# A change to a kernel

A Trainium2 kernel in Tile. Each change is traced through the code before it is run; then its result is given, and at the end why.

## The inputs

From the reference program:

~~~python
D_MODEL = 1024
BATCH = 1
SEQ = 512
DEPTH = 1
MEM_LEN = 256
A_HEADS = 8
A_HEAD_DIM = 64
A_WIDTH = A_HEADS * A_HEAD_DIM
MOBA_BLOCK = 256
MOBA_TOPK = 3
Q_BLOCK = 128
G_HEADS = 4
G_WIDTH = D_MODEL - A_WIDTH
G_HEAD_V = G_WIDTH // G_HEADS
G_KEY_WIDTH = G_WIDTH // 2
G_HEAD_K = G_KEY_WIDTH // G_HEADS
G_GATE_RANK = 16
G_GATE_NORM = 16.0
G_CHUNK = 64
MIX_WIDTH = A_WIDTH + G_WIDTH
IN_SPLITS = (A_WIDTH, A_WIDTH, A_WIDTH, G_KEY_WIDTH, G_KEY_WIDTH, G_WIDTH, G_GATE_RANK, G_WIDTH)
IN_COLS = 3 * A_WIDTH + 2 * G_KEY_WIDTH + G_WIDTH + G_GATE_RANK + G_WIDTH
X_HEADS = 4
X_HEAD_DIM = D_MODEL // X_HEADS
D_FF = 4 * D_MODEL
RP_BUCKETS = 32
RP_MAX_DIST = 128
EPS = 1e-6
kernel_name = "hybrid_moba_gla_xattn_block"
_drawn_inputs = setup_inputs
def setup_inputs(seed: int = 0) -> dict:
    key = jax.random.key(seed)
    ks = jax.random.split(key, 20)
    def nrm(k, shape, scale):
        return jax.random.normal(k, shape, jnp.float32) * scale
    def gain(k, shape):
        return 1.0 + 0.05 * jax.random.normal(k, shape, jnp.float32)
    L = DEPTH
    return {
        "x": nrm(ks[0], (BATCH, SEQ, D_MODEL), 1.0),
        "mem": nrm(ks[1], (BATCH, MEM_LEN, D_MODEL), 1.0),
        "rp_table": nrm(ks[2], (RP_BUCKETS, A_HEADS), 0.5),
        "norm_mix": gain(ks[3], (L, D_MODEL)),
        "w_in": nrm(ks[4], (L, D_MODEL, IN_COLS), D_MODEL ** -0.5),
        "w_gate_up": nrm(ks[5], (L, G_GATE_RANK, G_KEY_WIDTH), G_GATE_RANK ** -0.5),
        "b_gate": nrm(ks[6], (L, G_KEY_WIDTH), 0.1),
        "g_norm": gain(ks[7], (L, G_HEAD_V)),
        "w_out": nrm(ks[8], (L, MIX_WIDTH, D_MODEL), MIX_WIDTH ** -0.5),
        "norm_xattn": gain(ks[9], (L, D_MODEL)),
        "norm_mem": gain(ks[10], (L, D_MODEL)),
        "w_xq": nrm(ks[11], (L, D_MODEL, D_MODEL), D_MODEL ** -0.5),
        "w_xkv": nrm(ks[12], (L, D_MODEL, 2 * D_MODEL), D_MODEL ** -0.5),
        "w_xo": nrm(ks[13], (L, D_MODEL, D_MODEL), D_MODEL ** -0.5),
        "norm_mlp": gain(ks[14], (L, D_MODEL)),
        "w_up": nrm(ks[15], (L, D_MODEL, D_FF), D_MODEL ** -0.5),
        "w_down": nrm(ks[16], (L, D_FF, D_MODEL), D_FF ** -0.5),
        "norm_final": gain(ks[17], (D_MODEL,)),
    }
def setup_inputs(seed=0):
    import zlib
    import numpy as np
    out = dict(_drawn_inputs(seed))
    spreads = {}
    factors = {'b_gate': 2.946, 'norm_xattn': 8.0, 'norm_mem': 7.622, 'norm_mlp': 6.148}
    for name, (base, spread) in spreads.items():
        noise = np.random.default_rng([zlib.crc32(name.encode()), seed]).standard_normal(out[name].shape)
        drawn = base * np.exp(spread * noise) if base else spread * noise
        out[name] = __import__('jax').numpy.asarray(drawn.astype(out[name].dtype))
    for name, factor in factors.items():
        out[name] = (out[name] * factor).astype(out[name].dtype)
    return out
~~~

## The kernel

This version passes the check below. Parts that the changes do not touch are left out, as marked.

~~~python
import math
from contextlib import ExitStack
import concourse.bass as bass
import concourse.tile as tile
from concourse import mybir
from concourse.masks import make_identity
from concourse._compat import with_exitstack
F16 = mybir.dt.float16
F32 = mybir.dt.float32
I32 = mybir.dt.int32
AF = mybir.ActivationFunctionType
ALU = mybir.AluOpType
AX = mybir.AxisListType
P = 128
T = 512
M = 256
KT = 8
EPS = 1e-6
NEG = -1e30
SW = 64.0
SA = 16.0
SP = 4096.0
SH = 1.0 / 16
NDIST = 384
LOOK = 3
LOOK_MLP = 5
LOOK_MEM = 6
UP = (
# ... lines 29 to 35 left out
):
    nc = tc.nc
    PE, ACT, DVE, POOL = nc.tensor, nc.scalar, nc.vector, nc.gpsimd
    PSUM = bass.MemoryType.PSUM
    ctx.enter_context(tc.manual_schedule(engines={mybir.EngineType.PE}))
    ACT.preload_act_table_set("natural_log_exp_and_others")
    pc = ctx.enter_context(tc.tile_pool(name="pc", bufs=1))
    pw = ctx.enter_context(tc.tile_pool(name="pw", bufs=1))
    pa = ctx.enter_context(tc.tile_pool(name="pa", bufs=8))
    pst = ctx.enter_context(tc.tile_pool(name="pst", bufs=2))
    psum = ctx.enter_context(tc.tile_pool(name="psum", bufs=1, space=PSUM))
    pdr = ctx.enter_context(tc.tile_pool(name="pdr", bufs=1, space=bass.MemoryType.DRAM))
    def bank(tag, bufs, name):
        return psum.tile([P, 512], F32, tag=tag, bufs=bufs, name=name)
    def gbank(name):
        return bank("pg", 3, name)
    def sbank(name):
        return bank("ps", 5, name)
    csb = pc.tile([P, 352], F32, name="csb")
    mks = [csb[:, 32 * i:32 * i + 32] for i in range(3)]
    wgu = csb[:, 96:352]
    gsb = pc.tile([P, 48], F32, name="gsb")
    nc.sync.dma_start(gsb, gains)
    ones = pc.tile([P, P], F32, name="ones")
    POOL.memset(ones, 1.0)
    ident = pc.tile([P, P], F32, name="ident")
    make_identity(nc, ident)
    one_c = ones[:, 0:1]
    eps_c = pc.tile([P, 1], F32, name="eps_c")
    POOL.memset(eps_c, EPS)
    gneg = pc.tile([P, 48], F32, name="gneg")
    DVE.tensor_scalar(gneg, gsb, -0.5, None, op0=ALU.mult)
    G_MIX, G_X, G_MEM, G_MLP, G_FIN, G_BG, G_GN = 0, 8, 16, 24, 32, 40, 42
    class Weights:
        def __init__(self):
            self.order = []
            self.done = 0
            self.tiles = {}
        def add(self, key, src, width=1024):
            self.order.append((key, src, width))
        def stage(self, width=1024):
            return pw.tile([P, width], F32, tag="wst", bufs=5, name=f"wst{self.done}")
        def load(self, src, width=1024):
            stg = self.stage(width)
            nc.sync.dma_start(stg, src)
            return stg
        def pieces(self, n):
# ... lines 83 to 85 left out
            wt = pw.tile([P, 2, width], F16, tag="whl", bufs=10, name=f"whl{self.done}")
# ... lines 87 to 95 left out
        def ahead(self, upto):
            while self.done < min(upto, len(self.order)):
                key, src, _ = self.order[self.done]
                if key[0] == "mem":
                    self.done += 1
                    src(self.load)
                    continue
                for _ in self.pieces(1):
                    pass
        def get(self, key, look=LOOK):
            pos = next(i for i, o in enumerate(self.order) if o[0] == key) if key not in self.tiles else self.tiles[key][0]
            self.ahead(pos + 1 + look)
            return self.tiles[key][1]
        def add_unit(self, m, j):
            a = {}
            def plain(r, c):
                def f():
                    a[r, c] = self.load(w_down[4 * (m + 4 * (r - 1)) + j + 2 * (c - 1)])
                    return a[r, c]
                return f
            def s3():
                a[2, 1] = plain(2, 1)()
                DVE.tensor_tensor(a[1, 1], a[1, 1], a[2, 1], op=ALU.subtract)
                return a[1, 1]
            def s1():
                a[2, 2] = plain(2, 2)()
                DVE.tensor_tensor(a[2, 1], a[2, 1], a[2, 2], op=ALU.add)
                return a[2, 1]
            def s2():
                DVE.tensor_tensor(a[1, 1], a[2, 2], a[1, 1], op=ALU.subtract)
                return a[1, 1]
            def s4():
                DVE.tensor_tensor(a[1, 2], a[1, 2], a[1, 1], op=ALU.subtract)
                return a[1, 2]
# ... lines 130 to 134 left out
            def plain():
                a["x"] = self.load(w_up[f])
                return a["x"]
            def s3():
                a["y"] = self.load(w_up[f + 16])
                DVE.tensor_tensor(a["x"][:, x1], a["x"][:, x1], a["y"][:, x1], op=ALU.subtract)
                return a["x"][:, x1]
            def s1():
                DVE.tensor_tensor(a["y"][:, x1], a["y"][:, x1], a["y"][:, x2], op=ALU.add)
                return a["y"]
            def s24():
                DVE.tensor_tensor(a["x"][:, x1], a["y"][:, x2], a["x"][:, x1], op=ALU.subtract)
                DVE.tensor_tensor(a["x"][:, x2], a["x"][:, x2], a["x"][:, x1], op=ALU.subtract)
                return a["x"]
# ... lines 149 to 156 left out
    W = Weights()
# ... lines 158 to 176 left out
    for n in (3, 7, 9, 10, 11):
        W.add(("tt", n), w_tt[n])
    for nm, ap in (("out", w_out), ("xq", w_xq), ("xo", w_xo)):
        for n in range(8):
            W.add((nm, n), ap[n])
    for j in range(2):
        for g in UP[j]:
# ... lines 184 to 188 left out
        for m in range(4):
            W.add_unit(m, j)
    def gemm_steps(ps, key, act, c0=0, c1=T, kts=range(8), start=True, stop=True, base=0, look=LOOK, **kw):
        wt = W.get(key, look).rearrange("p s (k c) -> p s k c", k=8)
        kts = list(kts)
        for i, kt in enumerate(kts):
            a = act[base + kt]
            st, sp = start and i == 0, stop and i == len(kts) - 1
            PE.matmul(ps, wt[:, 0, kt, :], a[:, 0, c0:c1], start=st, stop=False, **kw)
            PE.matmul(ps, wt[:, 0, kt, :], a[:, 1, c0:c1], start=False, stop=False, **kw)
            PE.matmul(ps, wt[:, 1, kt, :], a[:, 0, c0:c1], start=False, stop=sp, **kw)
            yield
    def gemm(*a, **k):
        for _ in gemm_steps(*a, **k):
            pass
    def gemm_tok_steps(ps, keys, act, t0, look=LOOK):
        ws = [W.get(k, look).rearrange("p s (k c) -> p s k c", k=2) for k in keys]
        for kt in range(8):
            w = ws[kt // 2]
            a = act[kt]
            st, sp = kt == 0, kt == 7
            PE.matmul(ps, a[:, 0, t0:t0 + P], w[:, 0, kt % 2, :], start=st, stop=False)
            PE.matmul(ps, a[:, 0, t0:t0 + P], w[:, 1, kt % 2, :], start=False, stop=False)
            PE.matmul(ps, a[:, 1, t0:t0 + P], w[:, 0, kt % 2, :], start=False, stop=sp)
            yield
    class Fill:
        def __init__(self):
            self.q = []
        def add(self, *gens):
            self.q.extend(gens)
        def __call__(self, n):
            while n > 0 and self.q:
                try:
                    next(self.q[0])
                    n -= 1
                except StopIteration:
                    self.q.pop(0)
        def until(self, left):
            while len(self.q) > left:
                self(1)
        def drain(self):
            self(1 << 30)
    fill = Fill()
    def split(dst_h, dst_l, src, scale):
        ACT.activation(dst_h, src, AF.Copy, scale=scale)
        DVE.scalar_tensor_tensor(dst_l, src, scale, dst_h, op0=ALU.mult, op1=ALU.subtract)
    def rstd_neg2(ssq, n, dim, nm, out=None):
        y = pst.tile([P, 512], F32, tag="ny", bufs=1, name=f"y{nm}")[:, :n]
        w = pst.tile([P, 512], F32, tag="nw", bufs=2, name=f"w{nm}")[:, :n]
        ACT.activation(w, ssq, AF.Ln, scale=1.0 / dim)
        ACT.activation(y, w, AF.Exp, scale=-0.5)
        ACT.activation(w, y, AF.Square)
        DVE.scalar_tensor_tensor(w, ssq, 1.0 / dim, w, op0=ALU.mult, op1=ALU.mult)
        o = w if out is None else out
        DVE.scalar_tensor_tensor(o, w, 3.0, y, op0=ALU.subtract, op1=ALU.mult)
        return o
    rstds = {}
    def norm_steps(xs, n, gcol, dst, c0, ssq, nm, inplace=False, keep=None):
        w = rstds[nm] = rstd_neg2(ssq, n, 1024, nm)
        for kt in range(8):
            y = xs[kt] if inplace else keep[kt] if keep else pst.tile([P, 256], F32, tag="yn", bufs=4, name=f"yn{nm}_{kt}")
            DVE.scalar_tensor_tensor(y, xs[kt], gneg[:, gcol + kt:gcol + kt + 1], w, op0=ALU.mult, op1=ALU.mult)
            split(dst[kt][:, 0, c0:c0 + n], dst[kt][:, 1, c0:c0 + n], y, SA)
            yield
    def norm_split(*a, **k):
        for _ in norm_steps(*a, **k):
            pass
    class SumSq:
        def __init__(self, acc, name):
            self.acc, self.n, self.name, self.i = acc, acc.shape[1], name, 0
        def add(self, src, eng=None):
            def square(dst):
                if eng is None:
                    ACT.activation(dst, src, AF.Square)
                else:
                    eng.tensor_tensor(dst, src, src, op=ALU.mult)
            if self.i == 0:
                square(self.acc)
            else:
                sq = pst.tile([P, 512], F32, tag="sq", bufs=2, name=f"sq{self.name}_{self.i}")[:, :self.n]
                square(sq)
                E = POOL if self.name[0] == "f" else DVE
                if self.i == 1:
                    E.tensor_scalar(self.acc, self.acc, 1024 * EPS / P, None, op0=ALU.add)
                E.tensor_tensor(self.acc, self.acc, sq, op=ALU.add)
            self.i += 1
        def total(self, last=None, between=None):
            ps = sbank(f"ssq{self.name}")[:, :self.n]
            PE.matmul(ps, ones, self.acc, start=True, stop=last is None)
            if last is not None:
                if between is not None:
                    between()
                sq = pst.tile([P, 512], F32, tag="sq", bufs=2, name=f"sq{self.name}_l")[:, :self.n]
                DVE.tensor_tensor(sq, last, last, op=ALU.mult)
                PE.matmul(ps, ones, sq, start=False, stop=True)
            return ps
    def sums(name, *parts):
        acc = pst.tile([P, 512], F32, tag="acc", bufs=1, name=f"acc{name}")
        return [SumSq(acc[:, a:b], f"{name}{a}") for a, b in parts]
    HALVES = ((0, T // 2), (T // 2, T))
    sx = ExitStack()
    px = sx.enter_context(tc.tile_pool(name="px", bufs=1, side="right"))
    kx = [px.tile([P, 2, M], F16, name=f"kx{n}") for n in range(8)]
    vx = [px.tile([P, 2, 1024], F16, name=f"vx{n}") for n in range(2)]
    sm = ExitStack()
    pm = sm.enter_context(tc.tile_pool(name="pm", bufs=1, side="right"))
    mixf = [pm.tile([P, T], F32, name=f"mix{n}") for n in range(8)]
    mix = [m.bitcast(F16).rearrange("p (s t) -> p s t", s=2) for m in mixf]
    s1 = ExitStack()
    p1 = s1.enter_context(tc.tile_pool(name="p1", bufs=1))
    SX = 4.0
    IX = -0.5 / (SW * SX)
    act0 = [pa.tile([P, 2, T], F16, tag="act", name=f"act0_{k}") for k in range(8)]
    wx = p1.tile([P, T], F32, name="wx")
    wxt = pc.tile([P, 4], F32, name="wxt")
    gx = pc.tile([P, 8], F32, name="gx")
    DVE.tensor_scalar(gx, gsb[:, G_MIX:G_MIX + 8], SX, None, op0=ALU.mult)
    s2 = ExitStack()
    pg = s2.enter_context(tc.tile_pool(name="pgla", bufs=1, reuse_waits="tile"))
    def tmp(nm):
        return p1.tile([P, T], F32, tag="yx", bufs=3, name=nm)
    warm = tmp("warm").bitcast(F16)[:, :T]
    DVE.memset(warm, 0.0)
    psw = gbank("warm")
    for _ in range(10):
        PE.matmul(psw, warm[:, 0:P], warm, start=True, stop=True)
    gq, gk, vg, va = {}, {}, [None] * 4, [None] * 4
    xf = [p1.tile([P, T], F32, tag="qk" if k < 6 else "va", bufs=6 if k < 6 else 4, name=f"xf{k}") for k in range(8)]
    accs = [pst.tile([P, 512], F32, tag=t, bufs=n, name=f"accx{i}") for i, (t, n) in enumerate((("acc", 1), ("nw", 2)))]
    gps = [(sbank if i < 3 else gbank)(f"g{i}") for i in range(4)]
    for j in range(4):
        for i, _ in enumerate(W.pieces(2)):
            k = 2 * j + i
            nc.sync.dma_start(xf[k], x_t[:, k, :])
            ACT.activation(act0[k][:, 0, :], xf[k], AF.Copy, scale=gx[:, k:k + 1])
            DVE.scalar_tensor_tensor(act0[k][:, 1, :], xf[k], gx[:, k:k + 1], act0[k][:, 0, :], op0=ALU.mult, op1=ALU.subtract)
            acc = accs[k // 4]
            sq = acc if k % 4 == 0 else pst.tile([P, 512], F32, tag="sq", bufs=2, name=f"sqx{k}")
            ACT.activation(sq, xf[k], AF.Square)
            if k == 0:
                POOL.tensor_scalar(acc, acc, 1024 * EPS / P, None, op0=ALU.add)
            elif k % 4:
                DVE.tensor_tensor(acc, acc, sq, op=ALU.add)
    nc.sync.dma_start(csb, consts)
    for j in range(4):
        w = W.tiles["gqk", j][1].rearrange("p s (k n c) -> p s k n c", k=2, n=4)
        for i in range(2):
            x = act0[2 * j + i]
            for n, ps in enumerate(gps):
                for a, b in ((0, 0), (0, 1), (1, 0)):
                    PE.matmul(ps, w[:, a, i, n, :], x[:, b, :], start=(j == 0 and i == 0 and a == 0 and b == 0),
                              stop=(j == 3 and i == 1 and a == 1), skip_group_check=True)
            if (j, i) == (3, 0):
                tot = sbank("ssx")
                for m, acc in enumerate(accs):
                    PE.matmul(tot, ones, acc, start=m == 0, stop=m == 1)
                rstd_neg2(tot, T, 1024, "x", wx)
    W.ahead(7)
    def evict(dst, ps, scale):
        DVE.scalar_tensor_tensor(dst, ps, scale * IX, wx, op0=ALU.mult, op1=ALU.mult)
    for n, ps in enumerate(gps):
        t = (gq, gk)[n % 2][n // 2] = pg.tile([P, T], F32, name=f"gqk{n}")
        evict(t, ps, (0.125, 1.0)[n % 2])
    IS = 1.0 / (SW * SA)
    rmask = tmp("rmask")
    POOL.memset(rmask, 1.0)
    POOL.memset(rmask.rearrange("p (n t) -> p n t", t=P)[:, :, 0:1], 0.0)
    psg = gbank("glr")
    wg = W.get("glr").rearrange("p s (k c) -> p s k c", k=8)
    for i in range(2):
        for a, b in ((0, 0), (0, 1), (1, 0)):
            for j in range(4):
                kt = 2 * j + i
                PE.matmul(psg[32 * j:32 * j + 32, :], wg[:, a, kt, :], act0[kt][:, b, :],
                          start=(i == 0 and a == 0 and b == 0), stop=(i == 1 and a == 1),
                          tile_position=(0, 32 * j), skip_group_check=True)
    glr = pg.tile([P, T], F32, tag="gz", bufs=5, name="glr")
    evict(glr, psg, 1.0)
    def v3(t, s):
        return t.rearrange("p (n t) -> p n t", t=s)
    def vg_steps(t):
        ps = gbank(f"vg{t}")
        yield from gemm_tok_steps(ps, [("vg", j) for j in range(4)], act0, t * P, 5)
        vg[t] = pg.tile([P, 512], F32, name=f"vgs{t}")
        ACT.activation(vg[t], ps, AF.Copy, scale=wxt[:, t:t + 1])
    def va_steps(t):
        ps = gbank(f"va{t}")
        yield from gemm_tok_steps(ps, [("va", j) for j in range(4)], act0, t * P)
        va[t] = p1.tile([P, 2, 512], F16, tag="va", bufs=4, name=f"vas{t}")
        split(va[t][:, 0, :], va[t][:, 1, :], ps, wxt[:, t:t + 1])
    aq, ak = {}, {}
    def qk_steps(p):
        for lst, col, sc in ((aq, 0, 0.125), (ak, 4, 1.0)):
            ps = gbank(f"qk{col + p}")
            yield from gemm_steps(ps, ("tt", col + p), act0)
            nm = f"qks{col + p}"
            lst[p] = p1.tile([P, 2, T], F16, tag="qk", bufs=6, name=nm) if p < 3 else pt.tile([P, 2, T], F16, name=nm)
            y = tmp(f"qkf{col + p}")
            evict(y, ps, SA * sc)
            split(lst[p][:, 0, :], lst[p][:, 1, :], y, 1.0)
    SM = 4.0
    EM = -0.5 * SA / (SW * SM)
    actm = [mix[k // 2][:, k % 2, :].rearrange("p (s t) -> p s t", s=2) for k in range(8)]
    gmem = pc.tile([P, 8], F32, name="gmem")
    DVE.tensor_scalar(gmem, gsb[:, G_MEM:G_MEM + 8], SM, None, op0=ALU.mult)
    wmt = pc.tile([P, 2], F32, name="wmt")
    wm = pg.tile([P, M], F32, name="wm")
    accm = pst.tile([P, 512], F32, tag="acc", bufs=1, name="accm")
    def mem_half(j):
        def f(load):
# ... lines 399 to 403 left out
            for i in range(2):
# ... lines 405 to 408 left out
                else:
                    sq = pst.tile([P, 512], F32, tag="sq", bufs=2, name=f"sqm{j}{i}")
                    ACT.activation(sq, mf, AF.Square)
                    DVE.tensor_tensor(accm, accm, sq, op=ALU.add)
        return f
    mem.extend(mem_half(j) for j in range(2))
    def memsum_steps():
        psm = sbank("ssm")[:, :M]
        PE.matmul(psm, ones, accm[:, :M], start=True, stop=False)
        PE.matmul(psm, ones, accm[:, M:], start=False, stop=True)
        rstd_neg2(psm, M, 1024, "m", wm)
        yield
    def memrow_steps():
        pw_ = sbank("wmt")
        for t in range(2):
            PE.transpose(pw_[:, t * P:t * P + P], wm[:, t * P:t * P + P], ident)
        DVE.tensor_scalar(wmt, pw_.rearrange("p (n t) -> p n t", t=P)[:, :2, 0], EM, None, op0=ALU.mult)
        yield
    def xk_steps(n):
        ps = gbank(f"xk{n}")[:, :M]
        for i, _ in enumerate(gemm_steps(ps, ("xk", n), actm, c1=M, look=LOOK_MEM)):
            if i % 2:
                yield
        kf = pst.tile([P, M], F32, tag="yn", bufs=4, name=f"kf{n}")
        DVE.scalar_tensor_tensor(kf, ps, EM, wm, op0=ALU.mult, op1=ALU.mult)
        split(kx[n][:, 0, :], kx[n][:, 1, :], kf, 1.0)
    def xv_steps(c, t):
        ps = gbank(f"xv{c}{t}")
        yield from gemm_tok_steps(ps, [("xv", 4 * c + j) for j in range(4)], actm, t * P, LOOK_MEM)
        cs = slice(c * 512, c * 512 + 512)
        split(vx[t][:, 0, cs], vx[t][:, 1, cs], ps, wmt[:, t:t + 1])
    def rg_steps(h):
        ps = gbank(f"rg{h}")
        yield from gemm_steps(ps, ("tt", 8 + h), act0)
        x = tmp(f"rgx{h}")
        e, u = (pst.tile([P, 512], F32, tag=t, bufs=2, name=f"rg{t}{h}") for t in ("sq", "nw"))
        evict(x, ps, 1.0)
        ACT.activation(e, x, AF.Exp, scale=-1.0)
        DVE.tensor_scalar(e, e, 1e30, None, op0=ALU.min)
        ACT.activation(u, e, AF.Ln, bias=one_c)
        ACT.activation(u, u, AF.Exp, scale=-1.0)
        DVE.scalar_tensor_tensor(e, e, 1.0, u, op0=ALU.add, op1=ALU.mult)
        DVE.scalar_tensor_tensor(u, e, 2.0, u, op0=ALU.subtract, op1=ALU.mult)
# ... lines 452 to 454 left out
    class Gla:
        def zl(self, nm):
            return pg.tile([P, T], F32, tag="gz", bufs=5, name=f"{nm}_{self.pr}")
        def __init__(self, pr):
            self.pr = pr
            bg = gsb[:, G_BG + pr:G_BG + pr + 1]
            psz = sbank(f"z{pr}")
            PE.matmul(psz, wgu[:, pr * P:pr * P + P], glr, start=True, stop=True)
            g = self.g = pg.tile([P, T], F32, tag="gg", bufs=1, name=f"g{pr}")
            DVE.tensor_scalar(g, psz, bg, 0.0, op0=ALU.add, op1=ALU.min)
            e = pg.tile([P, T], F32, tag="ge", bufs=1, name=f"e{pr}")
# ... lines 466 to 469 left out
            b = self.b = pg.tile([P, T], F32, tag="gb", bufs=2, name=f"b{pr}")
# ... lines 471 to 473 left out
        def dref(self, src, s, ref, nm):
            d = pg.tile([P, T], F32, tag="gd", bufs=2, name=f"{nm}_{self.pr}")
            n = T // s
            DVE.tensor_tensor(v3(d, s), v3(src, s), v3(src, s)[:, :, ref:ref + 1].to_broadcast([P, n, s]), op=ALU.subtract)
            return d
        def prep_fine(self):
            q, k = gq[self.pr], gk[self.pr]
            d = self.dref(self.g, 8, 3, "dF")
            qF, kF = self.zl("qF"), self.zl("kF")
            ACT.activation(qF, d, AF.Exp, scale=1.0 / 16)
            ACT.activation(kF, d, AF.Exp, scale=-1.0 / 16)
            DVE.tensor_tensor(qF, qF, q, op=ALU.mult)
            DVE.tensor_tensor(kF, kF, k, op=ALU.mult)
            return kF, qF
        def prep_level(self, s):
            q, k = gq[self.pr], gk[self.pr]
            d = self.dref(self.b, 2 * s, s - 1, f"d{s}")
            dv, qv, kv = v3(d, 2 * s), v3(q, 2 * s), v3(k, 2 * s)
            if s <= 16:
                qz, kz = self.zl(f"qz{s}"), self.zl(f"kz{s}")
                POOL.memset(v3(qz, 2 * s)[:, :, :s], 0.0)
                POOL.memset(v3(kz, 2 * s)[:, :, s:], 0.0)
            else:
                qz = kz = self.zl(f"z{s}")
            qzv, kzv = v3(qz, 2 * s), v3(kz, 2 * s)
            ACT.activation(qzv[:, :, s:], dv[:, :, s:], AF.Exp, scale=1.0 / 16)
            ACT.activation(kzv[:, :, :s], dv[:, :, :s], AF.Exp, scale=-1.0 / 16)
            DVE.tensor_tensor(qzv[:, :, s:], qzv[:, :, s:], qv[:, :, s:], op=ALU.mult)
            DVE.tensor_tensor(kzv[:, :, :s], kzv[:, :, :s], kv[:, :, :s], op=ALU.mult)
            return kz, qz
        def banks(self):
            self.psl = [sbank(f"psL{self.pr}{hh}") for hh in range(2)]
        def small(self, off, kq):
            kk, qq = kq
            for J in range(4):
                for m in range(4):
                    for hh in range(2):
                        r, c = slice(64 * hh, 64 * hh + 64), J * P + 32 * m
                        PE.matmul(self.psl[hh][32 * m:32 * m + 32, off + J * 32:off + J * 32 + 32], kk[r, c:c + 32],
                                  qq[r, c:c + 32], start=True, stop=True,
                                  tile_position=(64 * hh, 32 * m), skip_group_check=True)
        def mid(self, z):
            for J in range(4):
                for m in range(2):
                    for hh in range(2):
                        r, c, o = slice(64 * hh, 64 * hh + 64), J * P + 64 * m, 384 + J * 32
                        PE.matmul(self.psl[hh][64 * m:64 * m + 32, o:o + 32], z[r, c:c + 32],
                                  z[r, c + 32:c + 64], start=True, stop=True,
                                  tile_position=(64 * hh, 64 * m), skip_group_check=True)
        def large(self, z):
            ps64 = sbank(f"ps64_{self.pr}")
            for J in range(4):
                for hh in range(2):
                    r, c = slice(64 * hh, 64 * hh + 64), J * P
                    PE.matmul(ps64[r, J * 64:J * 64 + 64], z[r, c:c + 64], z[r, c + 64:c + 128],
                              start=True, stop=True, tile_position=(64 * hh, 64 * hh), skip_group_check=True)
            adg = self.adg = pg.tile([P, 8, P], F32, tag="adg", bufs=1, name=f"adg{self.pr}")
            POOL.memset(adg, 0.0)
            ac = pg.tile([P, 8, 32], F32, tag="ac", bufs=1, name=f"ac{self.pr}")
            for hh in range(2):
                a4 = ac[:, 4 * hh:4 * hh + 4, :]
                d4 = adg[:, 4 * hh:4 * hh + 4, :]
                mb = [mk.unsqueeze(1).to_broadcast([P, 4, 32]) for mk in (mks[0], mks[1].bitcast(I32), mks[2].bitcast(I32))]
                p4 = [self.psl[hh][:, o:o + P].rearrange("p (n t) -> p n t", t=32) for o in (0, 128, 256, 384)]
                DVE.tensor_tensor(a4, p4[0], mb[0], op=ALU.mult)
                DVE.copy_predicated(a4, mb[1], p4[1])
                DVE.copy_predicated(a4, mb[2], p4[2])
                for m in range(2):
                    r = slice(64 * m, 64 * m + 32)
                    ACT.copy(d4[r, :, 64 * m + 32:64 * m + 64], p4[3][r, :, :])
                ACT.copy(d4[0:64, :, 64:128], ps64[64 * hh:64 * hh + 64, 0:256].rearrange("p (n t) -> p n t", t=64))
            for m in range(4):
                r = slice(32 * m, 32 * m + 32)
                DVE.tensor_copy(adg[r, :, r], ac[r, :, :])
        def prep_cross(self):
            q, k, b = gq[self.pr], gk[self.pr], self.b
            kc = self.kc = self.zl("kc")
            d = self.dref(b, P, P - 1, "dc")
            ACT.activation(kc[:, :384], d[:, :384], AF.Exp, scale=-1.0 / 16)
            DVE.tensor_tensor(kc[:, :384], kc[:, :384], k[:, :384], op=ALU.mult)
            et = self.et = pg.tile([P, 4], F32, tag="et", bufs=1, name=f"et{self.pr}")
            ACT.activation(et, v3(b, P)[:, :, P - 1], AF.Exp, scale=1.0 / 16)
            qb = self.qb = self.zl("qb")
            ACT.activation(qb[:, :384], b[:, 128:512], AF.Exp, scale=1.0 / 16)
            DVE.tensor_tensor(qb[:, :384], qb[:, :384], q[:, 128:512], op=ALU.mult)
        def keys(self):
            ps = sbank(f"kT{self.pr}")
            for J in range(3):
                PE.transpose(ps[:, J * P:J * P + P], self.kc[:, J * P:J * P + P], ident)
            self.kT = pg.tile([P, 384], F32, tag="kT", bufs=1, name=f"kT{self.pr}")
            ACT.copy(self.kT, ps[:, 0:384])
        def states(self):
            ps = sbank(f"st{self.pr}")
            for J in range(3):
                for hh in range(2):
                    h = 2 * self.pr + hh
                    PE.matmul(ps[64 * hh:64 * hh + 64, J * P:J * P + P], self.kT[:, J * P + 64 * hh:J * P + 64 * hh + 64],
                              vg[J][:, h * P:h * P + P], start=True, stop=True,
                              tile_position=(0, 64 * hh), skip_group_check=True)
            st = self.st = pg.tile([P, 384], F32, tag="st", bufs=1, name=f"st{self.pr}")
            ACT.copy(st[:, 0:P], ps[:, 0:P])
            for J in (1, 2):
                c = slice(J * P, J * P + P)
                DVE.scalar_tensor_tensor(st[:, c], st[:, J * P - P:J * P], self.et[:, J:J + 1], ps[:, c], op0=ALU.mult, op1=ALU.add)
        def outp(self):
            self.po = [sbank(f"go{2 * self.pr + hh}") for hh in range(2)]
            for hh in range(2):
                h = 2 * self.pr + hh
                for J in range(4):
                    PE.matmul(self.po[hh][:, J * P:J * P + P], vg[J][:, h * P:h * P + P], self.adg[:, hh * 4 + J, :],
                              start=J == 0, stop=False, skip_group_check=True)
            for J in range(1, 4):
                for hh in range(2):
                    r = slice(64 * hh, 64 * hh + 64)
                    PE.matmul(self.po[hh][:, J * P:J * P + P], self.st[r, J * P - P:J * P], self.qb[r, J * P - P:J * P],
                              start=False, stop=J == 3, skip_group_check=True)
            self.sq = []
            for hh in range(2):
                sq = pg.tile([P, T], F32, tag="gd", bufs=2, name=f"gsq{2 * self.pr + hh}")
                ACT.activation(sq, self.po[hh], AF.Square)
                self.sq.append(sq)
        def norm(self, hh):
            h = 2 * self.pr + hh
            pv = sbank(f"gss{h}")
            PE.matmul(pv, ones, self.sq[hh], start=True, stop=True)
            v = pg.tile([P, T], F32, tag="gd", bufs=2, name=f"gv{h}")
            ACT.activation(v, pv, AF.Identity, bias=eps_c, scale=1.0 / (P * SA * SA))
            w = rstd_neg2(v, T, 1.0, f"g{h}")
            DVE.scalar_tensor_tensor(mixf[4 + h], self.po[hh], gneg[:, G_GN:G_GN + 1], w, op0=ALU.mult, op1=ALU.mult)
    oh = pst.tile([P, 512], F32, tag="acc", bufs=1, name="oh")[0:33, :NDIST]
    nc.sync.dma_start(oh, onehot)
    rpt = pc.tile([33, 8], F32, name="rpt")
    POOL.memset(rpt, 1.0)
    nc.sync.dma_start(rpt[0:32, :], rp)
    psb = sbank("bv")
    PE.matmul(psb[0:8, 0:NDIST], rpt, oh, start=True, stop=True)
    bvec = pst.tile([P, 512], F32, tag="sq", bufs=2, name="bvec")[0:8, :NDIST]
    DVE.tensor_copy(bvec, psb[0:8, 0:NDIST])
    bscr1 = pdr.tile([8, NDIST], F32, name="bscr1")
    nc.gpsimd.dma_start(bscr1, bvec)
    bscr = pdr.tile([8, P, T], F32, name="bscr")
    nc.gpsimd.dma_start(
        bass.AP(tensor=bscr.tensor, offset=bscr.offset, ap=[[P * T, 8], [T + 1, P], [1, NDIST]]),
        bass.AP(tensor=bscr1.tensor, offset=bscr1.offset, ap=[[NDIST, 8], [0, P], [1, NDIST]]),
    )
    bias = {}
    def load_bias(p):
        bias[p] = []
        for hh in range(2):
            h = 2 * p + hh
            bq = (pt if p % 2 else p1).tile([P, T], F32, tag="bq", bufs=2, name=f"bq{h}")
            nc.sync.dma_start(bq[:, 256:], bscr[h, :, 127:383])
            POOL.tensor_copy(bq[:, :256], bq[:, 256:257].to_broadcast([P, 256]))
            bias[p].append(bq)
    fill.add(*[vg_steps(t) for t in range(4)], qk_steps(0), qk_steps(1), memsum_steps())
    fill.add(xk_steps(0), xk_steps(1), memrow_steps(), *[xk_steps(n) for n in range(2, 8)])
    fill.add(*[xv_steps(c, t) for c in range(2) for t in range(2)])
    fill(7)
    gl = [Gla(0), Gla(1)]
    pw_ = sbank("wxt")
    for t in range(4):
        PE.transpose(pw_[:, t * P:t * P + P], wx[:, t * P:t * P + P], ident)
    DVE.tensor_scalar(wxt, pw_.rearrange("p (n t) -> p n t", t=P)[:, :, 0], SA * IX, None, op0=ALU.mult)
    for pr in range(2):
        if pr == 1:
            load_bias(0)
        G = gl[pr]
        f, z8 = G.prep_fine(), G.prep_level(8)
        fill(24 if pr == 0 else 8)
        G.banks()
        G.small(0, f)
        z16 = G.prep_level(16)
        fill(4)
        G.small(128, z8)
        z32 = G.prep_level(32)
        fill(4)
        G.small(256, z16)
        z64 = G.prep_level(64)
        fill(6)
        G.mid(z32[0])
        G.prep_cross()
        fill(6)
        G.large(z64[0])
        fill(6)
        G.keys()
        fill(6)
        G.states()
        fill(6)
        G.outp()
        fill(6)
        for hh in range(2):
            G.norm(hh)
            fill(4)
        if pr == 0:
            fill.add(rg_steps(0))
    fill.drain()
    s2.close()
    s3 = ExitStack()
    pt = s3.enter_context(tc.tile_pool(name="patt", bufs=1, reuse_waits="tile"))
    class Pair:
        def __init__(self, p):
            self.p, self.pr = p, {}
            self.bq = bias.pop(p)
            self.sm = pt.tile([P, 3, 4, 2], F32, tag="sm4", bufs=2, name=f"sm4_{p}")
        def score(self, qt):
            p = self.p
            n = P * (qt + 1)
            pss = [sbank(f"s{p}_{qt}_{hh}")[:, :n] for hh in range(2)]
            qs = slice(qt * P, qt * P + P)
            for i, (a, b) in enumerate(((0, 0), (0, 1), (1, 0))):
                for hh, ps in enumerate(pss):
                    r = slice(64 * hh, 64 * hh + 64)
                    PE.matmul(ps, aq[p][r, a, qs], ak[p][r, b, :n], start=i == 0, stop=i == 2)
            mx, ng, sm = (self.sm[:, i, qt, :] for i in range(3))
            for hh, ps in enumerate(pss):
                s = self.pr[qt, hh] = pt.tile([P, n], F32, tag=f"p{qt}", bufs=2, name=f"p{p}_{qt}_{hh}")
# ... lines 690 to 700 left out
        def parts(self, qt):
            if qt == 3:
                self.pq = [pt.tile([P, 2, 10, P], F16, tag="pq", bufs=3, name=f"pq{self.p}_{hh}") for hh in range(2)]
# ... lines 704 to 713 left out
        def trans(self):
            self.ph = []
            for hh in range(2):
                pT = pt.tile([P, 20, P], F16, tag="pT", bufs=3, name=f"pT{self.p}_{hh}")
                nc.sync.dma_start(pT, self.pq[hh].rearrange("p s n t -> p (s n t)"), transpose=True)
                self.ph.append(pT.rearrange("p (s n) t -> p s (n t)", s=2))
    def attn_out(pair):
        p = pair.p
        ps = sbank(f"o{p}")
        offs = (0, 512, 1024, 896)
        for kt in range(4):
            n = T - P * kt
            for a, b in ((0, 0), (0, 1), (1, 0)):
                for hh in range(2):
                    h = 2 * p + hh
                    PE.matmul(ps[64 * hh:64 * hh + 64, P * kt:T], va[kt][:, a, 64 * h:64 * h + 64],
                              pair.ph[hh][:, b, offs[kt]:offs[kt] + n],
                              start=(kt == 0 and a == 0 and b == 0), stop=(kt == 3 and a == 1),
                              tile_position=(0, 64 * hh), skip_group_check=True)
        split(mix[p][:, 0, :], mix[p][:, 1, :], ps, 1.0 / SP)
    NPRE = 4
    early = {}
    def early_steps():
        for kts in ((0, 1, 4, 5), (6,), (7,)):
            for n in range(NPRE):
                if n not in early:
                    early[n] = sbank(f"out{n}")
                yield from gemm_steps(early[n], ("out", n), mix, 0, T, kts, start=kts[0] == 0, stop=False, skip_group_check=True)
    def residual_steps(nm, act, hf, ssq):
        c0 = hf * HT
        ns = range(8)
        if nm == "out":
            ns = range(NPRE, 8)
            if hf == 0:
                for n in range(NPRE):
                    yield from gemm_steps(early[n], (nm, n), act, 0, T, (2, 3), start=False, skip_group_check=True)
                    DVE.scalar_tensor_tensor(xr[n], early[n], IS, xr[n], op0=ALU.mult, op1=ALU.add)
                    for i in range(2):
# ... lines 752 to 759 left out
    def load_xr():
        for k in range(8):
            xr[k] = pa.tile([P, T], F32, tag="act", name=f"xr{k}")
            nc.sync.dma_start(xr[k], x_t[:, k, :])
    HT = T // 2
    ssq = sums("out", *HALVES)
    fill.add(qk_steps(2), *[va_steps(t) for t in range(4)], qk_steps(3), *[rg_steps(h) for h in (1, 2, 3)])
    pairs = {}
    for i in range(5):
        if i < 4:
            pairs[i] = Pair(i)
            if i < 3:
                load_bias(i + 1)
        if i in (2, 3):
            fill.until({2: 4, 3: 3}[i])
# ... lines 775 to 796 left out
    pb = ctx.enter_context(tc.tile_pool(name="pb", bufs=8, reuse_waits="tile"))
    def new_act(nm):
        return [pb.tile([P, 2, T], F16, tag="act2", name=f"{nm}{k}") for k in range(8)]
    def normed(nm, hf, ssq, gcol, dst, keep=None):
        c0 = hf * HT
        norm_split([xr[k][:, c0:c0 + HT] for k in range(8)], HT, gcol, dst, c0, ssq, f"{nm}{hf}", keep=keep)
    s4 = ExitStack()
    pq = s4.enter_context(tc.tile_pool(name="pq", bufs=8, reuse_waits="tile"))
# ... lines 805 to 812 left out
    qx = [pq.tile([P, 2, T], F16, tag="qx", name=f"qx{n}") for n in range(8)]
    ox = [pq.tile([P, 2, T], F16, tag="ox", name=f"ox{n}") for n in range(8)]
    def xq_steps(hf):
        c0 = hf * HT
        for n in range(8):
            ps = gbank(f"xq{n}_{hf}")[:, :HT]
            yield from gemm_steps(ps, ("xq", n), act2, c0, c0 + HT)
            split(qx[n][:, 0, c0:c0 + HT], qx[n][:, 1, c0:c0 + HT], ps, 1.0 / (16.0 * SW))
    class XHead:
        def __init__(self, h, hf):
            self.h, self.c0, self.nm = h, hf * HT, f"{h}_{hf}"
        def score(self):
            h, c0, nm = self.h, self.c0, self.nm
            ps = sbank(f"xs{nm}")
            for qt in range(2):
                qs = slice(c0 + qt * P, c0 + qt * P + P)
# ... lines 829 to 834 left out
            sm = pq.tile([P, 6], F32, tag="xsm", bufs=3, name=f"xsm{nm}")
            DVE.tensor_reduce(sm[:, 0:2], ps.rearrange("p (n t) -> p n t", t=M), axis=AX.X, op=ALU.max)
            DVE.tensor_scalar(sm[:, 2:4], sm[:, 0:2], -1.0 / (SA * SA), None, op0=ALU.mult)
            pr = pq.tile([P, 2, M], F32, tag="xp", bufs=3, name=f"xp{nm}")
# ... lines 839 to 843 left out
            xq = pq.tile([P, 2, 2, 2, P], F16, tag="xpq", bufs=2, name=f"xpq{nm}")
# ... lines 845 to 848 left out
            pT = pq.tile([P, 8, P], F16, tag="xpT", bufs=3, name=f"xpT{nm}")
            nc.sync.dma_start(pT, xq.rearrange("p s m q t -> p (s m q t)"), transpose=True)
            self.pT = pT.rearrange("p (s n) t -> p s (n t)", s=2)
        def outp(self):
            h, c0 = self.h, self.c0
            ps = sbank(f"xo{self.nm}")
            for dt in range(2):
                o = ps[:, dt * HT:dt * HT + HT]
                dc = slice((2 * h + dt) * P, (2 * h + dt) * P + P)
                for mt in range(2):
                    ms = slice(mt * HT, mt * HT + HT)
                    PE.matmul(o, vx[mt][:, 0, dc], self.pT[:, 0, ms], start=(mt == 0), stop=False)
                    PE.matmul(o, vx[mt][:, 0, dc], self.pT[:, 1, ms], start=False, stop=False)
                    PE.matmul(o, vx[mt][:, 1, dc], self.pT[:, 0, ms], start=False, stop=(mt == 1))
            for dt in range(2):
                split(ox[2 * h + dt][:, 0, c0:c0 + HT], ox[2 * h + dt][:, 1, c0:c0 + HT],
                      ps[:, dt * HT:dt * HT + HT], 1.0 / SP)
# ... lines 866 to 898 left out
    ph = ctx.enter_context(tc.tile_pool(name="ph", bufs=1, reuse_waits="tile"))
    hs, right = {}, {}
    def up_steps(f, c0, c1, last=True):
# ... lines 902 to 904 left out
        r = ph.tile([P, T], F32, tag="hr", bufs=2, name=f"hr{f}_{c0}")[:, :n]
        if f not in hs:
            hs[f] = ph.tile([P, T], F32, tag="hs", bufs=4, name=f"hs{f}")
# ... lines 908 to 915 left out
    def combine(x, y):
        for o, u, v in ((x[:, :HT], x[:, HT:], x[:, :HT]), (x[:, HT:], y[:, HT:], x[:, HT:]),
                        (y[:, HT:], y[:, HT:], x[:, :HT]), (y[:, :HT], y[:, :HT], y[:, HT:])):
            DVE.tensor_tensor(o, u, v, op=ALU.subtract)
    def quarters(f):
        x, y = hs[f], hs[f + 16]
        b11 = ph.tile([P, 2, HT], F16, tag="b11", bufs=8, name=f"b11_{f}")
        b2, t13, t42 = (ph.tile([P, 2, T], F16, tag=t, bufs=8, name=f"{t}_{f}") for t in ("b2", "t13", "t42"))
        split(b11[:, 0, :], b11[:, 1, :], x[:, :HT], 1.0)
        split(b2[:, 0, :], b2[:, 1, :], y, 1.0)
        combine(x, y)
        split(t13[:, 0, :], t13[:, 1, :], x, 1.0)
        split(t42[:, 0, :], t42[:, 1, :], y, 1.0)
        for p, t in ((1, b11), (2, b2[:, :, :HT]), (3, b2[:, :, HT:]), (5, t13[:, :, :HT]), (7, t13[:, :, HT:]),
                     (4, t42[:, :, :HT]), (6, t42[:, :, HT:])):
            right[p, f] = t
    ynorm = {k: ph.tile([P, T], F32, tag="yu", bufs=10, name=f"ynorm{k}") for k in (0, 4, 1, 5, 2, 6, 3, 7)}
    rup = {}
    def rup_steps():
        for k in range(4):
# ... lines 936 to 942 left out
            t13, t42 = (ph.tile([P, 2, T], F16, tag="yu", bufs=10, name=f"{t}_{k}") for t in ("u13", "u42"))
# ... lines 944 to 949 left out
    IU = IS * SH ** 0.5
    def pair_steps(f, order):
        hs[f], hs[f + 16] = (ph.tile([P, T], F32, tag="hs", bufs=4, name=f"hs{g}") for g in (f, f + 16))
        x, y = hs[f], hs[f + 16]
        c11, c12, c21, c22 = x[:, :HT], x[:, HT:], y[:, :HT], y[:, HT:]
        copy = lambda o, ps: ACT.activation(o, ps, AF.Copy, scale=IU)
        acc = lambda o, ps: DVE.scalar_tensor_tensor(o, ps, IU, o, op0=ALU.mult, op1=ALU.add)
        bank = {}
        where = {1: "a", 6: "a", 7: "a", 4: "a", 2: "b", 5: "c", 3: "c"}
        lefts = {1: ("up12", 0), 2: ("up12", 4), 7: ("up7", 0), 5: ("up54", 0), 4: ("up54", 4), 6: ("up63", 0), 3: ("up63", 4)}
        for p in order:
            k = where[p]
            start = k not in bank
            if start:
                bank[k] = (gbank if k == "b" else sbank)(f"u{k}{f}")[:, :HT]
            ps = bank[k]
            nm, k0 = lefts[p]
# ... lines 967 to 977 left out
            elif p == 2:
                acc(c11, ps)
            elif p == 6:
                copy(c12, ps)
            elif p == 5:
                copy(c22, ps)
            elif p == 7:
                acc(c22, ps)
            elif p == 3:
                acc(c12, ps)
                DVE.scalar_tensor_tensor(x, x, 0.0, x, op0=ALU.max, op1=ALU.mult)
            elif p == 4:
# ... lines 990 to 994 left out
    def merge(a, na, b, nb):
        live = [(a, na), (b, nb)]
        while live:
            for g in list(live):
                for _ in range(g[1]):
                    try:
                        next(g[0])
                    except StopIteration:
                        live.remove(g)
                        break
                    yield
    def chain(*gens):
        for g in gens:
            yield from g
    def up_group(g):
        both = lambda f: chain(up_steps(f, 0, T), up_steps(f + 16, 0, T))
        if len(g) == 1:
            return both(g[0])
        if g[1] is None:
            return pair_steps(g[0], (1, 2, 6, 5, 7, 3, 4))
        return merge(pair_steps(g[0], (1, 2, 5, 6, 3, 7, 4)), 4, both(g[1]), 2)
    ID = 1.0 / (SW * SH)
    parts = ((0, HT), (HT, HT + 128), (HT + 128, T))
    ssf = sums("f", *parts)
    def product(ps, m, j, p, kts, start, c=slice(0, HT)):
        w = W.get(("p", m, j, p), LOOK_MLP).rearrange("p s (k c) -> p s k c", k=8)
        for kt in kts:
            b = right[p, 8 * j + kt]
            st, sp = start and kt == 0, kt == 7
            PE.matmul(ps, w[:, 0, kt, :], b[:, 0, c], start=st, stop=False, skip_group_check=not start)
            PE.matmul(ps, w[:, 0, kt, :], b[:, 1, c], start=False, stop=False, skip_group_check=not start)
            PE.matmul(ps, w[:, 1, kt, :], b[:, 0, c], start=False, stop=sp, skip_group_check=not start)
            yield
    class Unit:
        def __init__(self, m, j):
            self.m, self.j, self.nm = m, j, f"{m}{j}"
            self.banks = {}
        def part(self, c):
            if c not in self.banks:
                self.banks[c] = (gbank if c == "b" else sbank)(f"{c}{self.nm}")[:, :HT]
            return self.banks[c]
        def keep(self, ps, nm):
            v = ph.tile([P, HT], F32, tag="v" + nm, bufs=2, name=f"v{nm}{self.nm}")
            ACT.activation(v, ps, AF.Copy, scale=ID)
            return v
        def finish(self, p):
            x1, x2 = (xr[self.m + 4 * i] for i in range(2))
            c11, c12, c21, c22 = x1[:, :HT], x1[:, HT:], x2[:, :HT], x2[:, HT:]
            add = lambda o, v: DVE.tensor_tensor(o, o, v, op=ALU.add)
            acc = lambda o, ps: DVE.scalar_tensor_tensor(o, ps, ID, o, op0=ALU.mult, op1=ALU.add)
            a, b, c = (self.banks.get(k) for k in "abc")
            if p == 1:
                add(c11, self.keep(a, "1"))
            elif p == 2:
                acc(c11, b)
            elif p == 6:
                add(c12, self.keep(a, "2"))
# ... lines 1052 to 1058 left out
            elif p == 3:
                acc(c12, c)
            elif p == 4:
                acc(c21, a)
        def steps(self, order):
            bank = {1: "a", 6: "a", 7: "a", 4: "a", 2: "b", 5: "c", 3: "c"}
            for p, kts in order:
                ps = self.part(bank[p])
                yield from product(ps, self.m, self.j, p, kts, p in (1, 2, 5))
                if kts[-1] == 7:
                    self.finish(p)
    NF = 2
# ... lines 1071 to 1083 left out
    for j in range(2):
        for m in range(4):
# ... lines 1086 to 1090 left out
            if j == 1:
                for (a, b), sq in zip(parts, ssf):
                    for n in (m, m + 4):
                        sq.add(xr[n][:, a:b])
        if j == 0:
            fill.add(*[up_group(g) for g in UP[1]])
            fill.drain()
    def scaled(i):
        a, b = parts[i]
        n = 512 // (b - a)
        ys = [pb.tile([P, n, b - a], F32, tag="act2", name=f"yf{k}_{i}") for k in range(0, 8, n)]
        for k in (0, 1, 2, 4, 5, 6, 3, 7):
            ACT.activation(ys[k // n][:, k % n, :], xr[k][:, a:b], AF.Copy, scale=gneg[:, G_FIN + k:G_FIN + k + 1])
        return ys
    def finish(i, tot, ys):
        a, b = parts[i]
        w = rstd_neg2(tot, b - a, 1024, f"fin{i}")
        n = 512 // (b - a)
        for k, y in enumerate(ys):
            DVE.tensor_tensor(y, y, w.unsqueeze(1).to_broadcast([P, n, b - a]), op=ALU.mult)
            nc.sync.dma_start(out_t[:, k * n:k * n + n, a:b], y)
            yield
    u, v = Unit(2, 1), Unit(3, 1)
# ... lines 1114 to 1120 left out
    fill.drain()
    for (a, b), sq in zip(parts[1:], ssf[1:]):
        sq.add(xr[6][:, a:b])
    fill.add(v.steps([(7, whole)]), u.steps([(3, range(4, 8))]), v.steps([(4, whole)]))
    fill.until(1)
    for (a, b), sq in zip(parts[1:], ssf[1:]):
# ... lines 1127 to 1132 left out
    for (a, b), sq in zip(parts[1:], ssf[1:]):
# ... lines 1134 to 1139 left out
    def last(o, ps):
        DVE.scalar_tensor_tensor(o, ps, ID, o, op0=ALU.mult, op1=ALU.add)
        return o
# ... lines 1143 to 1156 left out
    def tiles(w):
        k, n = w.shape
        u = w.reshape(k // 1024, 8, 128, n // 128, 128).transpose(3, 0, 2, 1, 4)
        return f(u.reshape(-1, 128, 1024))
    def wides(w):
        k, n = w.shape
        u = w.reshape(4, 2, 128, n // 512, 512).transpose(3, 0, 2, 1, 4)
        return f(u.reshape(-1, 128, 1024))
    def cols(v):
        return v.reshape(-1, 128).T
# ... lines 1167 to 1173 left out
    oh = np.zeros((33, NDIST), np.float32)
# ... lines 1175 to 1183 left out
        oh[bk, m] = SA * SA
# ... lines 1185 to 1207 left out
def kernel(**inputs):
# ... lines 1209 to 1215 left out
    for name, a in laid.items():
        arrays[f"in_{name}"] = a
        args.append(nc.dram_tensor(f"in_{name}", a.shape, mybir.dt.from_np(a.dtype), kind="ExternalInput").ap())
    args.append(nc.dram_tensor("out_t", (128, 8, 512), F32, kind="ExternalOutput").ap())
# ... lines 1220 to 1225 left out
~~~

## The check

Each version is built for the chip and then run in the instruction-level simulator with its race detector on. The run must end, and the outputs must be finite and agree with the reference within bounds. A version can fail by a data race, a semaphore race, a deadlock, NaN or inf, wrong values, a read of memory that it has not written, or a refusal by the build. The simulator fills memory that was never written with NaN and refuses most reads of bytes that still belong to an earlier tile. Tile gives a tile its slot at its first write; tiles of one tag take their slots in the order in which the code first writes them, while other ready work may be reordered; a deadlock over slots is found when the kernel is built. The race detector takes semaphore waits and drains, with what follows from them, as order. Queue order serves between TensorE's matmuls and transposes, except in the row-tile case below; on another engine it does not order a compute instruction's write after an earlier compute instruction's read, whatever the distance. It also counts as data races, when nothing orders them, two engines on one PSUM bank and 32-partition quadrant, reads included; two matmuls from different row tiles of one tiling mode into one bank and quadrant; and two Pool instructions in which different Q7 cores both read or both write the same 16 partitions, the cores being counted from each operand's start partition. A wait on an engine's compute instruction covers its earlier compute instructions. Most reads of SBUF or PSUM bytes last written under another tensor's name are refused, padding included.

## Change 1, to the kernel above

~~~diff
--- before.py
+++ after.py
@@ -600,22 +600,23 @@
             ACT.activation(v, pv, AF.Identity, bias=eps_c, scale=1.0 / (P * SA * SA))
             w = rstd_neg2(v, T, 1.0, f"g{h}")
             DVE.scalar_tensor_tensor(mixf[4 + h], self.po[hh], gneg[:, G_GN:G_GN + 1], w, op0=ALU.mult, op1=ALU.mult)
-    oh = pst.tile([P, 512], F32, tag="acc", bufs=1, name="oh")[0:33, :NDIST]
-    nc.sync.dma_start(oh, onehot)
-    rpt = pc.tile([33, 8], F32, name="rpt")
-    POOL.memset(rpt, 1.0)
-    nc.sync.dma_start(rpt[0:32, :], rp)
-    psb = sbank("bv")
-    PE.matmul(psb[0:8, 0:NDIST], rpt, oh, start=True, stop=True)
-    bvec = pst.tile([P, 512], F32, tag="sq", bufs=2, name="bvec")[0:8, :NDIST]
-    DVE.tensor_copy(bvec, psb[0:8, 0:NDIST])
-    bscr1 = pdr.tile([8, NDIST], F32, name="bscr1")
-    nc.gpsimd.dma_start(bscr1, bvec)
     bscr = pdr.tile([8, P, T], F32, name="bscr")
-    nc.gpsimd.dma_start(
-        bass.AP(tensor=bscr.tensor, offset=bscr.offset, ap=[[P * T, 8], [T + 1, P], [1, NDIST]]),
-        bass.AP(tensor=bscr1.tensor, offset=bscr1.offset, ap=[[NDIST, 8], [0, P], [1, NDIST]]),
-    )
+    def table():
+        oh = tmp("oh")[0:33, :NDIST]
+        nc.sync.dma_start(oh, onehot)
+        rpt = pc.tile([33, 8], F32, name="rpt")
+        POOL.memset(rpt, 1.0)
+        nc.sync.dma_start(rpt[0:32, :], rp)
+        psb = sbank("bv")
+        PE.matmul(psb[0:8, 0:NDIST], rpt, oh, start=True, stop=True)
+        bvec = tmp("bvec")[0:8, :NDIST]
+        DVE.tensor_copy(bvec, psb[0:8, 0:NDIST])
+        bscr1 = pdr.tile([8, NDIST], F32, name="bscr1")
+        nc.gpsimd.dma_start(bscr1, bvec)
+        nc.gpsimd.dma_start(
+            bass.AP(tensor=bscr.tensor, offset=bscr.offset, ap=[[P * T, 8], [T + 1, P], [1, NDIST]]),
+            bass.AP(tensor=bscr1.tensor, offset=bscr1.offset, ap=[[NDIST, 8], [0, P], [1, NDIST]]),
+        )
     bias = {}
     def load_bias(p):
         bias[p] = []
@@ -635,8 +636,6 @@
         PE.transpose(pw_[:, t * P:t * P + P], wx[:, t * P:t * P + P], ident)
     DVE.tensor_scalar(wxt, pw_.rearrange("p (n t) -> p n t", t=P)[:, :, 0], SA * IX, None, op0=ALU.mult)
     for pr in range(2):
-        if pr == 1:
-            load_bias(0)
         G = gl[pr]
         f, z8 = G.prep_fine(), G.prep_level(8)
         fill(24 if pr == 0 else 8)
@@ -654,10 +653,14 @@
         G.prep_cross()
         fill(6)
         G.large(z64[0])
+        if pr == 0:
+            table()
         fill(6)
         G.keys()
         fill(6)
         G.states()
+        if pr == 1:
+            load_bias(0)
         fill(6)
         G.outp()
         fill(6)
~~~

### Trace

1. The diff, hunk by hunk.
   - Hunk 1: the relative-position table code moves into `table()`. `oh` goes from tag "acc" (pool `pst`, bufs 1) to `tmp("oh")`, tag "yx" (pool `p1`, bufs 3). `bvec` goes from tag "sq" (bufs 2) to `tmp("bvec")`, also "yx". `rpt`, `psb` (tag "ps"), `bscr1` and both gpsimd DMAs keep their text. `bscr` stays outside.
   - Hunk 2: `load_bias(0)` leaves the head of trip `pr == 1`.
   - Hunk 3: `table()` is called in trip `pr == 0` after `G.large(z64[0])`; `load_bias(0)` is called in trip `pr == 1` after `G.states()`. Tag "bq" of `p1` and DRAM `bscr` are touched.

2. Names and lifetimes. `table()` uses `tmp`, `pc`, `pdr`, `sbank`, `bscr`, `onehot`, `rp`, `rpt`. `tmp` is defined after `p1` opens, and `bscr` is assigned just above the function. `p1` lives in `s1`, whose close is not in the printed lines before this point; `s2.close()` comes after the loop and closes only `pg`. `load_bias(0)` takes `p1` since `p % 2` is 0, so `pt`, created after `s2.close()`, is not needed. `Pair(0)` does `bias.pop(p)` in the later loop, so `bias[0]` exists by then. No name is missing.

3. Shapes. `tmp` gives [128, 512] F32; `[0:33, :NDIST]` is 33 x 384 and `[0:8, :NDIST]` is 8 x 384. The matmul contracts 33 partitions of `rpt` [33, 8] with `oh` [33, 384] into `psb[0:8, 0:384]`, 1536 bytes of a 2 KiB bank. The DVE copy reads PSUM and writes SBUF, which the Trainium skill allows that engine. All operands start at partition 0, as before. The DMA to `bscr1` moves all 8 x 384. Legal.

4. Can "yx" deadlock with three slots? First-write order: `warm`, `rmask`, then the `qkf` tiles. The fill units before `table()` are 7 + 24 + 4 + 4 + 6 + 6 = 51. Four `vg_steps` take 32 yields; `qk_steps(0)` takes yields 33 to 48. Unit 49 is the first of `qk_steps(1)`, so the resume that ended `qk_steps(0)` already traced `qkf0` and `qkf4`. In rotation: warm 0, rmask 1, qkf0 2, qkf4 0, oh 1, bvec 2.
   - `qk_steps` calls `tmp`, `evict` and `split` with no yield between, so no "yx" tile is half used when `table()` begins.
   - `rmask` has its readers in Gla's `__init__`, partly left out; both objects are built by `gl = [Gla(0), Gla(1)]` before the loop, and the printed Gla methods do not read it.
   - `warm` is read only by the ten warm matmuls.
   `oh` and `bvec` take at most two of three. The next, `qkf1`, can take the slot of `qkf4`, and `qkf5` that of `oh` after the one matmul. Every wait points to earlier work.

5. Can the PE order close a cycle? TensorE alone is manually scheduled. The `bv` matmul now follows `large`. It needs `oh` and `rpt` by DMA, and a "ps" bank. The DMA of `oh` needs the slot in step 4, whose former readers lie earlier; `rpt` needs the Pool memset, then its own DMA, a tracked write after write. None of these needs a later matmul. A stall is possible, a cycle is not.

6. PSUM banks, tag "ps", five slots. The last six before `bv`: `z0`, `z1`, `wxt`, `psL00`, `psL01`, `ps64_0`. The first three are evicted into SBUF before the small products proceed; the psL banks and `ps64_0` are read in `large` by DVE and ACT. So at most three are unreleased when `bv` is taken. After it come `kT0`, `st0`, `go0`, `go1`, `gss0`. `bv` is freed by `DVE.tensor_copy(bvec, ...)`, which waits only for `qkf0`'s readers and the matmul. `go0` and `go1` are kept until `norm`, leaving three slots. `ssm` and `wmt` come through the fill as before, and each frees through DVE or ACT work inside its own step.
   Does a bank conflict arise between row tiles, with `psL` in tiles 0 and 64? Re-use of a bank follows its readers, and those waited on its matmuls, so nothing overlaps.

7. The removed tags. "acc" now goes accx0, accm, then the `sums` tiles, with `oh` gone; "sq" loses one tenant. Did `oh` give accm an order that something needs? accm is written by `mem_half` (partly left out) and read by `memsum_steps`; Tile tracks both through the tile itself. The next tenant is the accumulator of `sums("out", ...)`, first written after the memory sums are traced. Fewer tenants bring no new wait.

8. DRAM. Does `load_bias(0)` read `bscr` before it is written? `table()` runs in trip 0, `load_bias` in trip 1, so the write is traced first and the read is a dependency on it. Coverage: element i of row p lands at p*512 + p + i, i from 0 to 383. Row 0 covers columns 0 to 383, row 64 covers 64 to 447, row 127 covers 127 to 510. The read `127:383` lies in all. The Trainium skill says that DMAs on one queue are not ordered by it, so the second gpsimd DMA must wait for the first: `bscr1` is the common tile, and Tile orders it. The 1-partition-step sources keep their text.

9. Pool. `POOL.memset(rpt, 1.0)` follows `POOL.memset(adg, 0.0)`; both write from partition 0, core k on partitions 16k on, so the same core meets the same partitions. They also have different bytes. `POOL.tensor_copy(bq[:, :256], bq[:, 256:257]...)` starts at partition 0 and reads what the sync DMA wrote, which Tile waits for.

10. "bq" slots. `bq0` and `bq1` are the first in `p1`'s tag, two slots, no predecessor. The tile is written wholly: columns 256 to 511 by DMA, 0 to 255 by Pool. Later `load_bias(2)` reuses them after pair 0, unchanged.

11. Space. No tag grows: "yx" tiles are already [128, 512] F32, and `rpt` was in `pc` before.

12. Weighing. Nothing found fails. The riskiest new access is `oh` and `bvec` in the three-slot tag "yx"; it closes because `y = tmp(...)`, `evict` and `split` in `qk_steps` run without a yield and `rmask`'s users are built before the loop. Second is the moved bias read, closed by `table()` in trip 0. The left-out lines of `__init__` are a small remaining doubt. The forecast is a pass.

Verdict before the run: it passes the check (chance of passing: 91 in 100).

### Result

The version passed the check. It also gave the right result on a Trainium2 chip.

## Why change 1 passed

A near version deadlocked:

~~~text
DeadlockException: Deadlock detected!
Tile adg1_1543 (needed by I-1544, InstMemset from kernel.py::531) is waiting for a slot of tag 'adg' of pool 'pgla' (bufs=1); all of that tag's slots are held by adg0_847.
Tile oh_866 (needed by I-867, InstDMACopy from kernel.py::606) is waiting for a slot of tag 'acc' of pool 'pst' (bufs=1); all of that tag's slots are held by accm_404.
Tile xr0_2615 (needed by I-2616, InstDMACopy from kernel.py::766) is waiting for a slot of tag 'act' of pool 'pa' (bufs=8); all of that tag's slots are held by act0_0_116, act0_1_117, act0_2_118, act0_3_119, act0_4_120, act0_5_121, act0_6_122, act0_7_123.
[cut]
~~~

From that version to this one:

~~~diff
--- before.py
+++ after.py
@@ -603,5 +603,5 @@
     bscr = pdr.tile([8, P, T], F32, name="bscr")
     def table():
-        oh = pst.tile([P, 512], F32, tag="acc", bufs=1, name="oh")[0:33, :NDIST]
+        oh = tmp("oh")[0:33, :NDIST]
         nc.sync.dma_start(oh, onehot)
         rpt = pc.tile([33, 8], F32, name="rpt")
@@ -610,5 +610,5 @@
         psb = sbank("bv")
         PE.matmul(psb[0:8, 0:NDIST], rpt, oh, start=True, stop=True)
-        bvec = pst.tile([P, 512], F32, tag="sq", bufs=2, name="bvec")[0:8, :NDIST]
+        bvec = tmp("bvec")[0:8, :NDIST]
         DVE.tensor_copy(bvec, psb[0:8, 0:NDIST])
         bscr1 = pdr.tile([8, NDIST], F32, name="bscr1")
~~~

The change could most easily have broken at the slot of `oh`. `bv`, `PE.matmul(psb[0:8, 0:NDIST], rpt, oh, ...)`, now stands in the middle of trip `pr == 0`, and TensorE runs in written order (`manual_schedule(engines={mybir.EngineType.PE})`).

By then `fill` has done 7+24+4+4+6+6 = 51 units. Four `vg_steps` (32), `qk_steps(0)` (16) and `qk_steps(1)` (16) come before `memsum_steps`, so the matmuls that read `accm` are traced on unit 65, after `bv`.

The near version keeps `oh` in tag "acc", bufs 1. Its message gives the result: `oh_866` waits for a slot held by `accm_404`. `accm` is freed only by the `memsum_steps` matmuls, which queue behind `bv`, and `bv` needs `oh`. The `adg1` and `xr0` lines likely follow, since their holders' TensorE readers also stand behind `bv`.

The line `oh = tmp("oh")[0:33, :NDIST]` prevents this. Earlier tenants of "yx" (`warm`, `rmask`, `qkf0`, `qkf4`) need no TensorE work written after `bv`. In the old kernel the "acc" form passed because `oh` stood before the fills, likely ahead of `accm`'s first write; the lines fixing that are partly left out.

The rule comes from the setting, the code and the message: one slot, an in-order engine, and a releasing reader behind the waiting one.

The trace in hindsight. Step 4 decided it: 51 units recounts, as do `qkf0` and `qkf4` traced by then and `oh` and `bvec` as two of three slots. Step 5 added that no wait of `bv` needs a later matmul.

Step 7 noted that `oh` leaves "acc" but did not see why that is necessary: `accm` would still be held at unit 51. Step 4 rested on the partly left-out `__init__` for the readers of `rmask`; the result settles that this slot frees. It also settles that the bank count in step 6 and the moved `load_bias(0)` in step 8 hold, in the check and, for the result, on the chip.

To carry over. When a block with a matmul moves later in a hand-ordered TensorE stream, check for each single-slot tile it fills whether the present holder's last TensorE reader is written before or after that matmul, counting queued fill units.
